# A change to a kernel

A Trainium2 kernel in raw Bass. Each change is traced through the code before it is run; then its result is given, and at the end why.

## The inputs

From the reference program:

~~~python
D_MODEL = 1024
BATCH = 1
SEQ = 512
DEPTH = 2
N_A_LAYERS = DEPTH // 2
N_B_LAYERS = DEPTH - N_A_LAYERS
SSM_EXPAND = 2
D_INNER = SSM_EXPAND * D_MODEL
SSM_HEAD_DIM = 64
SSM_HEADS = D_INNER // SSM_HEAD_DIM
SSM_GROUPS = 4
SSM_STATE = 128
CONV_WIDTH = 4
CHUNK = 256
CONV_DIM = D_INNER + 2 * SSM_GROUPS * SSM_STATE
SSM_IN_DIM = D_INNER + CONV_DIM + SSM_HEADS
MLA_HEADS = 16
QK_NOPE = 64
QK_ROPE = 32
V_HEAD = 64
Q_LORA = 384
KV_LORA = 256
ROPE_BASE = 10000.0
Q_BLOCK = 128
MLA_IN_DIM = Q_LORA + MLA_HEADS * V_HEAD
EPS = 1e-6
DEPTH_2 = 1
CHUNK_2 = 128
A_WIDTH = D_MODEL
A_HEADS = 8
A_HEAD_DIM = A_WIDTH // A_HEADS
B_WIDTH = D_MODEL
B_GROUPS = 16
B_GROUP_DIM = B_WIDTH // B_GROUPS
CONV_WIDTH_2 = 3
D_FF = ((8 * D_MODEL // 3 + 127) // 128) * 128
N_IN = 2 * A_WIDTH + 3 * B_WIDTH + 2 * D_MODEL
_drawn_inputs = setup_inputs
def setup_inputs(seed=0):
    out = dict(first_inputs(seed))
    for name, value in second_inputs(seed + 1).items():
        if name != "x":
            out[name + "_2"] = value
    return out
def setup_inputs(seed=0):
    import zlib
    import numpy as np
    out = dict(_drawn_inputs(seed))
    spreads = {}
    factors = {'g_pre': 3.906,
     'ssm_conv_b': 4.161,
     'ssm_g_out': 6.064,
     'kv_g_in': 8.0,
     'kv_g_latent': 8.0,
     'mla_g_q': 8.0,
     'g_final': 82.313,
     'sgu_norm_2': 100.375,
     'sgu_b_2': 92.041,
     'ffn2_norm_2': 20.116,
     'ssm_D': 2.926,
     'ffn1_norm_2': 8.0,
     'mix_norm_2': 3.879,
     'conv_w_2': 3.138,
     'w_proj_b_2': 3.172}
    for name, (base, spread) in spreads.items():
        noise = np.random.default_rng([zlib.crc32(name.encode()), seed]).standard_normal(out[name].shape)
        drawn = base * np.exp(spread * noise) if base else spread * noise
        out[name] = __import__('jax').numpy.asarray(drawn.astype(out[name].dtype))
    for name, factor in factors.items():
        out[name] = (out[name] * factor).astype(out[name].dtype)
    return out
~~~

## The kernel

This version passes the check below. Parts that the changes do not touch are left out, as marked.

~~~python
from collections import defaultdict
from contextlib import ExitStack
import numpy as np
import concourse.bass as bass
from concourse import mybir
F32 = mybir.dt.float32
F32R = mybir.dt.float32r
BF16 = mybir.dt.bfloat16
I32 = mybir.dt.int32
ACT = mybir.ActivationFunctionType
ALU = mybir.AluOpType
AX = mybir.AxisListType
D = 1024
S = 512
KT = D // 128
EPS = 1e-6
FT = 22
NR = 4
NS = 3
AHEAD = NS - 1
N_CONST = 16
BIG = -3.0e38
SCALE = 96 ** -0.5
MAGIC = 12582912.0
PI = float(np.float32(np.pi)) - 2e-7
OFF = [0, 512, 896, 1152]
# ... lines 27 to 32 stand in the diff
        ("sgu_norm", 8), ("conv_w2", 24), ("ffn2_norm", 8), ("final_norm", 8), ("dt_bias", 1), ("A_log", 1),
        ("inv", 1), ("sign", 1)]
def vec_columns():
    at, out = 0, {}
    for name, n in VECS:
        out[name] = (at, n)
        at += n
    return out, at
# ... lines 41 to 62 stand in the diff
    seq += [("ssm_out_a", k) for k in range(8)]
    seq += [("ssm_out_b", n) for n in range(8)]
# ... lines 65 to 69 left out
    for f in ("ffn1", "ffn2"):
# ... lines 71 to 73 left out
        if f == "ffn1":
# ... lines 75 to 78 left out
            for j in range(8):
                seq += [("mix_in", 32 + j), ("proj_a", j), ("mix_in", 40 + j), ("proj_b", j)]
            seq += [("mix_out", n) for n in range(8)]
# ... lines 82 to 95 stand in the diff
        del gates[:]
        steps.append(("tile", n, mine, side))
        for what, m in mine:
            if what == "zgate" and m % 4 == 3:
                due.append((no + 1, ("gfold", m // 4)))
                due.append((no + 2, ("gsum", m // 4)))
# ... lines 102 to 116 stand in the diff
        if n < 16:
            steps.append(("zed", n))
# ... lines 119 to 145 stand in the diff
        steps.append(("y", q))
# ... lines 147 to 152 left out
def turn_pieces():
    rest, out = 2 * np.pi, []
    for _ in range(4):
# ... lines 156 to 171 left out
    def up(self):
        self.n += 1
        return self.h
class Waits:
    def __init__(self, engine):
        self.engine = engine
        self.met = {}
    def wait_ge(self, sem, value):
        if self.met.get(sem.name, 0) < value:
            self.met[sem.name] = value
            self.engine.wait_ge(sem, value)
class Banks:
    def __init__(self):
        self.bank, self.full, self.empty, self.before, self.top = {}, {}, {}, {}, {}
    def place(self, key, bank, full, empty):
        self.bank[key], self.full[key], self.empty[key] = bank, full, empty
        self.before[key] = self.top.get(bank)
        self.top[bank] = key
class Ring:
    def __init__(self, ids):
        self.ids, self.at = ids, 0
    def next(self):
        b = self.ids[self.at % len(self.ids)]
        self.at += 1
        return b
class Squares:
    def __init__(self):
        self.slot, self.square, self.folded, self.gone = {}, {}, {}, {}
        self.n, self.turn, self.last = 0, 0, [None, None]
    def add(self, key):
        self.n += 1
        self.square[key] = self.n
# ... lines 204 to 209 left out
    def fold(self, key):
        self.folded[key] = len(self.folded) + 1
# ... lines 212 to 214 left out
def build_in(nc, dr, out, top):
    def sem(name):
        return top.enter_context(nc.semaphore(name))
    def sb(name, shape, dt=F32, stack=top):
        return stack.enter_context(nc.sbuf_tensor(name, shape, dt))
    raw = [sb(f"raw{i}", [128, 1024]) for i in range(NR)]
    wr = [sb(f"wr{i}", [128, 1024], F32R) for i in range(NS)]
    wl = [sb(f"wl{i}", [128, 1024], F32R) for i in range(NS)]
    XR = sb("XR", [128, KT, S], F32R)
    XL = sb("XL", [128, KT, S], F32R)
    H = sb("H", [128, KT, S])
    SQ = [sb(f"SQ{i}", [128, S]) for i in range(2)]
    ACC = sb("ACC", [128, S])
    TB = sb("TB", [128, S])
    RS = sb("RS", [128, S])
    cols, nv = vec_columns()
    vec = sb("vec", [128, nv])
    ident = sb("ident", [128, 128])
    ones = sb("ones", [128, 128])
    identb = sb("identb", [128, 128], BF16)
    mneg = sb("mneg", [128, 128], BF16)
    SV, SS, RN, RQ, RT, RP, GV, GW, GN = [sb(n, [128, 4]) for n in ("SV", "SS", "RN", "RQ", "RT", "RP", "GV", "GW",
                                                                     "GN")]
    gain2 = sb("gain2", [128, KT])
    PB = [top.enter_context(nc.psum_tensor(f"pb{i}", [128, S], F32)) for i in range(8)]
# ... lines 240 to 245 stand in the diff
    before = sb("before", [128, 128], F32, ph2)
    U = [sb(f"U{i}", [128, S + 3], F32, ph2) for i in range(2)]
    CV = [sb(f"CV{i}", [128, S], F32, ph2) for i in range(2)]
    XD = sb("XD", [128, 4, 4, 128], F32, ph2)
    BC = sb("BC", [128, 2, S], F32, ph2)
    CB = [sb(f"CB{i}", [128, 1280], F32, ph2) for i in range(2)]
    LL = [sb(f"LL{i}", [128, 2, 1664], F32, ph2) for i in range(2)]
    CH = sb("CH", [64, S], F32R, ph2)
    HQ = sb("HQ", [128, 128], F32R, ph2)
    DT, T1, T2, T3, CM = [sb(n, [128, 128], F32, ph2) for n in ("DT", "T1", "T2", "T3", "CM")]
    DTT = sb("DTT", [128, 4, 32], F32, ph2)
    NCT = sb("NCT", [128, 4, 32], F32, ph2)
    CMT = sb("CMT", [128, 4, 32], F32, ph2)
    negA = sb("negA", [128, 1], F32, ph2)
    prior = sb("prior", [128, 1], F32, ph2)
# ... lines 261 to 281 left out
    ph = ExitStack()
# ... lines 283 to 288 left out
    VG = sb("VG", [128, 4, 1024], F32, ph2)
# ... lines 290 to 308 left out
    def col(name, i=0):
        at = cols[name][0] + i
# ... lines 311 to 316 stand in the diff
    s_res = sem("s_res")
# ... lines 318 to 328 stand in the diff
    s_zed, s_zsilu, s_zg, s_ynorm = sem("s_zed"), sem("s_zsilu"), sem("s_zg"), sem("s_ynorm")
    s_yhi, s_ylo = sem("s_yhi"), sem("s_ylo")
    s_rotarg, s_sin, s_rot = sem("s_rotarg"), sem("s_sin"), sem("s_rot")
    s_craw, s_kr, s_krope, s_ckhi, s_cklo = [sem("s_" + n) for n in ("craw", "kr", "krope", "ckhi", "cklo")]
    s_cqhi, s_cqlo = sem("s_cqhi"), sem("s_cqlo")
    s_rk, s_tq, s_sg, s_sgs, s_v, s_vt = sem("s_rk"), sem("s_tq"), sem("s_sg"), sem("s_sgs"), sem("s_v"), sem("s_vt")
    s_qp, s_kp, s_qe, s_qt, s_kh = sem("s_qp"), sem("s_kp"), sem("s_qe"), sem("s_qt"), sem("s_kh")
# ... lines 336 to 338 left out
    s_hn, s_ga, s_gs, s_up, s_hg, s_hhi, s_hlo = [sem("s_" + n) for n in ("hn", "ga", "gs", "up", "hg", "hhi", "hlo")]
    s_vg, s_vsq, s_vgn, s_ug, s_ugg = [sem("s_" + n) for n in ("vg", "vsq", "vgn", "ug", "ugg")]
    s_mt, s_g1, s_gu, s_yahi, s_yalo = [sem("s_" + n) for n in ("mt", "g1", "gu", "yahi", "yalo")]
    s_c1, s_mid, s_cwx, s_ybhi, s_yblo = [sem("s_" + n) for n in ("c1", "mid", "cwx", "ybhi", "yblo")]
    s_e, s_es, s_proj, s_mg, s_mghi, s_mglo = [sem("s_" + n) for n in ("e", "es", "proj", "mg", "mghi", "mglo")]
    s_fin = sem("s_fin")
    seq = unit_order()
    unit = {name: i for i, name in enumerate(seq)}
    steps, last_gates, tail = ssm_steps()
    convs = [x[1] for x in steps if x[0] == "conv"]
    conv_no = {n: i for i, n in enumerate(convs)}
# ... lines 350 to 358 left out
    def whole(name, n):
# ... lines 360 to 368 stand in the diff
            for n in {"m1": ("m1", "m2"), "m2": ()}.get(s, (s,)):
# ... lines 370 to 375 left out
    bk = Banks()
# ... lines 377 to 389 stand in the diff
                    bk.place("spread x", 3, (s_spread, spreads["x"] + 1), (s_rs, 1))
# ... lines 391 to 401 left out
                    bk.place("sum " + s, 3, (s_sums, sums_no[s]), (s_sv, taken[s]))
# ... lines 403 to 408 stand in the diff
        elif what == "y":
# ... lines 410 to 415 left out
    ring = Ring([0, 1, 2])
# ... lines 417 to 421 left out
    ring = Ring([4, 5, 6, 0, 1])
# ... lines 423 to 438 left out
    ring = Ring([0, 1])
# ... lines 440 to 460 left out
    ring = Ring([0, 1, 2, 4, 5, 6])
# ... lines 462 to 464 left out
        ring = Ring([0, 1, 2, 4, 5, 6, 7])
# ... lines 466 to 490 left out
    ring, mring = Ring([0, 1, 2]), Ring([4, 5, 6, 7])
# ... lines 492 to 496 left out
    ring = Ring([0, 1, 2, 4, 5, 6, 7])
# ... lines 498 to 512 left out
    def width(j):
        return dr[seq[j][0]][seq[j][1]].shape[1]
    block = top.enter_context(nc.Block())
    @block.sync
    def _(e):
        w = Waits(e)
        for j in range(len(seq)):
            name, n = seq[j]
            if j >= NR:
# ... lines 522 to 528 stand in the diff
                w.wait_ge(s_xlo, tile_x(5, 7))
                w.wait_ge(s_sq, sq.square["mx", 7])
                e.dma_start(BB[:, :], dr["sgu_b"]).then_inc(s_bias, 16)
                e.dma_start(WS[:, :, :], dr["sgu_w"]).then_inc(s_ws, 16)
# ... lines 533 to 537 left out
    def _(e):
# ... lines 539 to 546 left out
        def opened(key):
            old = bk.before[key]
            if old is not None:
                w.wait_ge(*bk.empty[old])
            return PB[bk.bank[key]]
# ... lines 552 to 554 left out
            return e.matmul(o, l, xr, start=False, stop=last)
# ... lines 556 to 562 stand in the diff
            m.then_inc(s_sums, 1)
# ... lines 564 to 570 left out
        def tile_of(key, name, n, xr, xl, k=KT, ready=None, side=None):
# ... lines 572 to 579 stand in the diff
                m = three(o[:, :], r[:, c], l[:, c], xr[:, t, :], xl[:, t, :], t == 0, t == k - 1)
            m.then_inc(s_unit, 1)
        def ssm_side(what, *m):
            if what == "xsum":
                sums("x")
            elif what == "xscale":
# ... lines 586 to 591 stand in the diff
                o = opened("flip")
                w.wait_ge(s_dt, 1)
                w.wait_ge(s_cm, 1)
                e.transpose(o[:, 0:128], DT[:, :], ident[:, :])
                e.transpose(o[:, 128:256], CM[:, :], ident[:, :]).then_inc(s_flip, 1)
# ... lines 597 to 614 left out
        def decays(q):
            w.wait_ge(s_chh, 1)
            w.wait_ge(s_chl, 1)
            for h in (2 * q, 2 * q + 1):
# ... lines 619 to 624 stand in the diff
            w.wait_ge(s_mul, q + 1)
# ... lines 626 to 630 left out
            m.then_inc(s_y, 1)
# ... lines 632 to 639 stand in the diff
                    heads(n)
# ... lines 641 to 661 left out
        def latents():
# ... lines 663 to 673 left out
            def side(i):
                if i == 0:
                    spread("kv")
                if i == 2:
                    sums("ck")
                if i == 4:
                    spread("ck")
                if i == 8:
                    sums("cq")
# ... lines 683 to 689 stand in the diff
                    o = opened(("v", hf, i))
# ... lines 691 to 774 left out
        def ffn(f):
            name = f"ffn{f + 1}"
            def side(j):
                if f == 0 and j == 1:
                    sums("m1", 0, "m")
                    sums("m2", 4, "m")
                if f == 0 and j == READY[0]:
                    spread("both")
                if f == 0 and j == READY[0] + 2:
                    spread("first")
                if f == 1 and j == 0:
                    sums("f2")
                if f == 1 and j == READY[1]:
# ... lines 788 to 794 stand in the diff
                    r, l = take(name + "_out", 3 * c + n)
# ... lines 796 to 801 left out
        def second_mixer():
# ... lines 803 to 837 left out
            for j in range(8):
# ... lines 839 to 841 left out
                w.wait_ge(s_yblo, 8)
# ... lines 843 to 849 stand in the diff
        ffn(0)
# ... lines 851 to 855 left out
    def _(e):
# ... lines 857 to 859 left out
        def hi():
            j = n_hi[0]
            n_hi[0] += 1
            if j >= len(seq):
                return
            w.wait_ge(s_raw[j % NR], 16 * (j // NR + 1))
            if j >= NS:
                w.wait_ge(s_unit, j - NS + 1)
            e.activation(wr[j % NS][:, 0:width(j)], raw[j % NR][:, 0:width(j)], ACT.Copy).then_inc(s_hi, 1)
        def square(key, src, gain=1.0):
            i = sq.slot.get(key)
            if i is None:
                e.activation(accs[key[0]][:, :], src, ACT.Square, scale=gain).then_inc(s_sq, 1)
                return
            if sq.gone[key] is not None:
                w.wait_ge(*sq_gone(sq.gone[key]))
            e.activation(SQ[i][:, :], src, ACT.Square, scale=gain).then_inc(s_sq, 1)
# ... lines 877 to 881 left out
        def gate(what, n):
            if what == "cgate":
                i = conv_no[n]
                dst = YN[:, n - 16, :] if n < 32 else BC[:, (n - 32) // 4, :]
                w.wait_ge(s_conv, i + 1)
                if n >= 32 and n % 4:
                    w.wait_ge(s_mix, 4 * (n % 4))
                e.activation(dst, CV[i % 2][:, :], ACT.Silu).then_inc(s_silu, 1)
            elif what == "zgate":
                w.wait_ge(s_zg, n + 1)
                if n % 4 == 0 and n >= 8:
# ... lines 893 to 911 stand in the diff
                    m = e.activation(v[:, 512 * k:512 * k + 128], o[:, 128 * k:128 * k + 128], ACT.Relu,
# ... lines 913 to 921 left out
        def y_hi(t):
            w.wait_ge(s_ynorm, t + 1)
            e.activation(YR[:, t, :], YN[:, t, :], ACT.Copy).then_inc(s_yhi, 1)
        def after_residual(stage, n, session, st, gain):
            w.wait_ge(s_res, 8 * stage + n + 1)
            square((session, n), H[:, n, :])
            if gain is not None:
                x_hi(n, H[:, n, :], col(gain, n))
# ... lines 930 to 940 stand in the diff
                    e.activation(T1[:, :], T1[:, :], ACT.Exp, scale=-1.0).then_inc(s_dtexp, 1)
                elif what == "zed":
                    i = n % 2
                    w.wait_ge(s_zed, n + 1)
# ... lines 945 to 1066 left out
        def second_mixer():
            for hf in range(2):
                for k in range(4):
                    hi()
                for i in range(4):
                    part = VG[:, i, 512 * hf:512 * hf + 512]
# ... lines 1073 to 1092 left out
            for j in range(8):
# ... lines 1094 to 1100 left out
                e.activation(MG[:, 0, j, :], CW[j % 2][:, :], ACT.Copy).then_inc(s_mghi, 1)
            for n in range(8):
# ... lines 1103 to 1108 stand in the diff
        w.wait_ge(s_vec, 16)
# ... lines 1110 to 1119 stand in the diff
        attention()
# ... lines 1121 to 1124 left out
    def _(e):
# ... lines 1126 to 1128 left out
        def lo():
            j = n_lo[0]
# ... lines 1131 to 1136 stand in the diff
        def fold(*key):
            w.wait_ge(s_sq, sq.square[key])
            acc = accs[key[0]]
            if key[1] > 1:
                w.wait_ge(s_fold, sq.folded[key[0], key[1] - 1])
            i = sq.slot[key]
            e.tensor_tensor(acc[:, :], acc[:, :], SQ[i][:, :], ALU.add).then_inc(s_fold, 1)
# ... lines 1144 to 1167 left out
        def root(key, n=D):
# ... lines 1169 to 1172 left out
        def row_scale(key):
            b = bk.bank["spread " + key]
            w.wait_ge(*bk.full["spread " + key])
            e.tensor_copy(RS[:, :], PB[b][:, :]).then_inc(s_rs, 1)
        def sum_of(key, n):
            w.wait_ge(*bk.full["sum " + key])
            if key != "g0":
# ... lines 1180 to 1191 stand in the diff
            w.wait_ge(c.h, c.n)
            e.scalar_tensor_tensor(out=T1[:, :], in0=DT[:, :], scalar=-1.0, in1=DT[:, :], op0=ALU.mult,
                                   op1=ALU.max).then_inc(s_dtabs, 1)
# ... lines 1195 to 1201 stand in the diff
                e.tensor_scalar(T1[:, :], DT[:, :], negA[:, 0:1], None, ALU.mult)
                e.memset(T2[:, :], 1.0).then_inc(c.up(), 1)
                w.wait_ge(c.h, c.n)
                e.tensor_tensor_scan(CM[:, :], T2[:, :], T1[:, :], 0.0, ALU.mult, ALU.add).then_inc(s_cum, 1)
            elif what == "zgate":
                yn = YN[:, n, :]
                w.wait_ge(s_zsilu, n + 1)
                w.wait_ge(s_yn, n + 1)
                e.tensor_tensor(yn, yn, SZ[n % 2][:, :], ALU.mult).then_inc(s_zg, 1)
                if n % 4 >= 2:
                    fold(f"g{n // 4}", n % 4 - 1)
# ... lines 1213 to 1236 stand in the diff
                g, k = m
                n = S - 128 * k
                w.wait_ge(*bk.full["mix", g, k])
                e.tensor_tensor(CB[g % 2][:, OFF[k]:OFF[k] + n], PB[bk.bank["mix", g, k]][:, 0:n], tri[:, 0:n],
                                ALU.mult).then_inc(s_cb, 1)
            elif what == "tok":
# ... lines 1243 to 1249 stand in the diff
                                PB[bk.bank["tok", t]][:, :].rearrange("p (s a d) -> p s a d", s=4, a=2),
                                DTT[:, :, h:h + 2].unsqueeze(3).to_broadcast([128, 4, 2, 64]), ALU.mult).then_inc(s_xd, 1)
# ... lines 1252 to 1261 left out
        def conv(n):
            i, ch = conv_no[n], n - 16
            u, cv = U[i % 2], CV[i % 2][:, :]
            w.wait_ge(*bk.full["p", n])
            w.wait_ge(s_rs, 1)
            e.tensor_tensor(u[:, 3:3 + S], PB[bk.bank["p", n]][:, :], RS[:, :], ALU.mult).then_inc(s_u, 1)
            w.wait_ge(s_u, i + 1)
            if i >= 2:
                w.wait_ge(s_silu, i - 1)
            e.tensor_scalar(cv, u[:, 0:S], col("conv_w", 4 * ch), col("conv_b", ch), ALU.mult, ALU.add).then_inc(c.up(), 1)
            for k in range(1, 4):
                w.wait_ge(c.h, c.n)
                e.scalar_tensor_tensor(out=cv, in0=u[:, k:k + S], scalar=col("conv_w", 4 * ch + k), in1=cv, op0=ALU.mult,
                                       op1=ALU.add).then_inc(then(s_conv, k == 3), 1)
# ... lines 1276 to 1278 left out
        def residual(stage, n, key, half=False):
# ... lines 1280 to 1324 left out
            yield
# ... lines 1326 to 1342 stand in the diff
                    key = ("p", n)
                    w.wait_ge(*bk.full[key])
                    e.tensor_tensor(SZ[n % 2][:, :], PB[bk.bank[key]][:, :], RS[:, :], ALU.mult).then_inc(s_zed, 1)
# ... lines 1346 to 1569 left out
        def second_mixer():
# ... lines 1571 to 1642 left out
            for j in range(8):
# ... lines 1644 to 1657 left out
                e.tensor_tensor(MG[:, 1, j, :], m, MG[:, 0, j, :].bitcast(F32), ALU.subtract).then_inc(s_mglo, 1)
            for n in range(8):
                lo()
                residual(3, n, ("mx", n))
                after_residual(n, "f2", 6, "ffn2_norm")
# ... lines 1663 to 1677 stand in the diff
        latents()
# ... lines 1679 to 1689 left out
    def _(e):
        w = Waits(e)
# ... lines 1692 to 1739 stand in the diff
                w.wait_ge(s_spread, spreads[key])
            e.tensor_scalar(dst[:, :].bitcast(I32), GV[:, :].bitcast(I32), -0.5, float(0x5F3759DF), ALU.mult,
                            ALU.add).then_inc(c.up(), 1)
# ... lines 1743 to 1750 left out
def lhs_tiles(w, cols):
    k = w.shape[0] // 128
    w = w[:, cols].reshape(k, 128, -1, 128)
    return np.ascontiguousarray(w.transpose(2, 1, 0, 3)).reshape(w.shape[2], 128, k * 128)
# ... lines 1755 to 1758 left out
def lay_out(inputs):
# ... lines 1760 to 1767 stand in the diff
        lhs_tiles(w, np.arange(512, 1024)).reshape(4, 128, 2, 1024).transpose(0, 2, 1, 3)).reshape(8, 128, 1024)
# ... lines 1769 to 1771 left out
    f["mla_in"] = lhs_tiles(z["mla_w_in"][0], np.arange(1408))
    up = z["kv_w_up"].reshape(256, 16, 128)
    f["ukv_v"] = rows_of(np.ascontiguousarray(up[:, :, 64:]).reshape(256, 1024), 512)
    base = np.arange(16)[:, None] * 96
# ... lines 1776 to 1793 left out
    def fold(a):
        return a.reshape(-1, 128).T
# ... lines 1796 to 1812 left out
def program(nc, f):
    dr = {}
    for n, a in f.items():
        dt = I32 if n == "positions" else F32
        dr[n] = nc.dram_tensor("in_" + n, a.shape, dt, kind="ExternalInput").ap()
    out = nc.dram_tensor("out_0", (8, 128, 512), F32, kind="ExternalOutput").ap()
    for n in ("ffn1_out", "ffn2_out"):
        dr[n] = Units(dr[n])
# ... lines 1821 to 1836 left out
~~~

## The check

Each version is built for the chip and then run in the instruction-level simulator with its race detector on. The run must end, and the outputs must be finite and agree with the reference within bounds. A version can fail by a data race, a semaphore race, a deadlock, NaN or inf, wrong values, a read of memory that it has not written, or a refusal by the build. The simulator fills memory that was never written with NaN and refuses most reads of bytes that still belong to an earlier tile.

## Change 1, to the kernel above

~~~diff
--- before.py
+++ after.py
@@ -27,6 +27,7 @@
 POFF = [0, 128, 384, 768]
 TOFF = [0, 512, 1024, 896]
 READY = [3, 1]
+POOL_LO = range(3, 9)
 MLA_ORDER = [3, 4, 5, 6, 0, 1, 2, 7, 8, 9, 10]
 VECS = [("g_pre0", 8), ("g_pre1", 8), ("conv_w", 96), ("conv_b", 24), ("ssm_D", 16), ("g_out", 16),
         ("kv_g_in", 8), ("kv_g_latent", 2), ("g_q", 3), ("g_final", 8), ("ffn1_norm", 8), ("mix_norm", 8),
@@ -41,22 +42,20 @@
 def conv_units(g):
     return [32 + g, 36 + g] + [16 + 4 * g + j for j in range(4)]
 def pair_units():
-    z, out = 0, []
-    for g in range(4):
-        rest = conv_units(g + 1) if g < 3 else []
-        for j in range(4):
-            mine = []
-            for i in range(2):
-                if rest and not (i == 1 and j % 2 == 1):
-                    mine.append(rest.pop(0))
-                else:
-                    mine.append(z)
-                    z += 1
-            out.append(mine)
+    rest = [n for g in (1, 2, 3) for n in conv_units(g)]
+    out, z = [[0, 1]], 2
+    for q in range(1, 16):
+        mine = []
+        for i in range(2):
+            if rest and not (i == 1 and q in (2, 4, 6, 8)):
+                mine.append(rest.pop(0))
+            else:
+                mine.append(z)
+                z += 1
+        out.append(mine)
     return out
 def unit_order():
-    seq = [("ssm_in", 40)]
-    seq += [("ssm_in", n) for n in conv_units(0)]
+    seq = [("ssm_in", n) for n in conv_units(0)]
     for units in pair_units():
         seq += [("ssm_in", n) for n in units]
     seq += [("ssm_in", 14), ("ssm_in", 15)]
@@ -82,14 +81,14 @@
     return seq
 def ssm_steps():
     steps, due, gates, no = [], [], [], 0
-    def tile(n):
+    def tile(n, early=()):
         nonlocal no
         no += 1
         now = [x for x in due if x[0] <= no]
-        side = []
+        side = list(early)
         for x in now:
             due.remove(x)
-            side.append(x[1])
+            side.append((7, x[1]))
             if x[1][0] == "gsum":
                 due.append((no + 3, ("gscale", x[1][1])))
         mine = gates[:]
@@ -102,15 +101,13 @@
     def conv(n):
         steps.append(("conv", n))
         gates.append(("cgate", n))
-        if n < 32:
-            wait = 2 if n >= 20 else 3
-            due.append((no + wait + (n == 16), ("tok", n - 16)))
-        elif n >= 36:
+        if 20 <= n < 32:
+            due.append((no + 2, ("tok", n - 16)))
+        elif n >= 37:
             g = n - 36
-            wait = 2 if g else 3
-            due.append((no + wait, ("mix", g, 0)))
-            due.append((no + wait, ("mix", g, 1)))
-            due.append((no + wait + 1, ("mix", g, 2)))
+            due.append((no + 2, ("mix", g, 0)))
+            due.append((no + 2, ("mix", g, 1)))
+            due.append((no + 3, ("mix", g, 2)))
             due.append((no + 4, ("mix", g, 3)))
     def unit(n):
         tile(n)
@@ -119,27 +116,37 @@
             gates.append(("zgate", n))
         else:
             conv(n)
-    early = conv_units(0)
-    tile(40)
-    due.append((2, ("xsum",)))
-    due.append((3, ("xscale",)))
-    tile(early[0])
-    tile(early[1])
+    tile(32)
+    steps.append(("dtraw", 0))
+    tile(36, [(4, ("xsum",))])
     steps.append(("dt", 0))
-    gates.append(("dtsum", 0))
-    due.append((6, ("prior",)))
-    conv(early[0])
-    conv(early[1])
-    due.append((7, ("flip",)))
-    for n in early[2:]:
-        unit(n)
+    tile(16, [(1, ("xscale",))])
+    conv(32)
+    tile(17, [(6, ("prior",))])
+    conv(36)
+    tile(18, [(6, ("flip",))])
+    conv(16)
+    tile(19, [(5, ("mix", 0, 0)), (5, ("mix", 0, 1))])
     steps.append(("decay", 0))
+    conv(17)
+    tile(0, [(3, ("mix", 0, 2)), (3, ("mix", 0, 3)), (4, ("tok", 0))])
+    conv(18)
+    steps.append(("decay", 1))
+    steps.append(("mul", 0))
+    tile(1, [(6, ("tok", 1))])
+    steps.append(("zed", 0))
+    conv(19)
+    steps.append(("zed", 1))
+    steps.append(("y", 0))
+    due += [(9, ("tok", 2)), (10, ("tok", 3))]
+    gates.append(("zgate", 0))
     for q, (one, two) in enumerate(pair_units()):
         if q == 0:
-            unit(one)
+            continue
+        if q == 2:
+            gates.append(("zgate", 1))
         steps.append(("mul", q))
-        if q > 0:
-            unit(one)
+        unit(one)
         if q < 15:
             steps.append(("decay", q + 1))
         unit(two)
@@ -240,6 +247,7 @@
     ph = ExitStack()
     YN = sb("YN", [128, 16, S], F32, ph)
     SZ = [sb(f"SZ{i}", [128, S], F32, ph) for i in range(2)]
+    DW = sb("DW", [128, KT, 32], F32, ph)
     ph2 = ExitStack()
     tri = sb("tri", [128, S], F32, ph2)
     pick = sb("pick", [64, 32], F32R, ph2)
@@ -311,6 +319,7 @@
         return vec[:, at:at + 1]
     s_raw = [sem(f"s_raw{i}") for i in range(NR)]
     s_x = [sem(f"s_x{i}") for i in range(KT)]
+    s_dw = sem("s_dw")
     s_vec, s_pos, s_bias, s_ws, s_out = sem("s_vec"), sem("s_pos"), sem("s_bias"), sem("s_ws"), sem("s_out")
     s_hi, s_lo, s_unit = sem("s_hi"), sem("s_lo"), sem("s_unit")
     s_xhi, s_xlo = sem("s_xhi"), sem("s_xlo")
@@ -318,11 +327,12 @@
     s_sq, s_fold, s_sums, s_sv = sem("s_sq"), sem("s_fold"), sem("s_sums"), sem("s_sv")
     s_groot, s_root, s_spread, s_rs, s_vroot = [sem("s_" + n) for n in ("groot", "root", "spread", "rs", "vroot")]
     s_const, s_warm = sem("s_const"), sem("s_warm")
+    s_xsq, s_xpart, s_xall = sem("s_xsq"), sem("s_xpart"), sem("s_xall")
     a_step, v_step, g_step = Chain(sem("s_act_step")), Chain(sem("s_dve_step")), Chain(sem("s_pool_step"))
-    s_dtev, s_dtabs, s_dtexp, s_dtrec, s_dtrelu, s_dt = [sem("s_dt" + n) for n in ("ev", "abs", "exp", "rec", "relu", "")]
+    s_dww, s_dtraw, s_dtev, s_dtabs, s_dtexp, s_dt = [sem("s_dt" + n) for n in ("w", "raw", "ev", "abs", "exp", "")]
     s_nega, s_cum, s_prior, s_pv = sem("s_nega"), sem("s_cum"), sem("s_prior"), sem("s_pv")
-    s_cm, s_hq, s_chh, s_chl = sem("s_cm"), sem("s_hq"), sem("s_chh"), sem("s_chl")
-    s_flip, s_nct = sem("s_flip"), sem("s_nct")
+    s_cm, s_cml, s_hq, s_chh, s_chl = [sem("s_" + n) for n in ("cm", "cml", "hq", "chh", "chl")]
+    s_flip, s_nct, s_cmt = sem("s_flip"), sem("s_nct"), sem("s_cmt")
     s_u, s_conv, s_silu = sem("s_u"), sem("s_conv"), sem("s_silu")
     s_mix, s_cb, s_tok, s_xd = sem("s_mix"), sem("s_cb"), sem("s_tok"), sem("s_xd")
     s_dec, s_ll, s_mul, s_y, s_yn = sem("s_dec"), sem("s_ll"), sem("s_mul"), sem("s_y"), sem("s_yn")
@@ -360,9 +370,9 @@
         return s_unit, unit[name, n] + 1
     def tile_x(stage, t):
         return 8 * stage + t + 1
-    sizes = {"x": 8, "g0": 4, "g1": 4, "g2": 4, "g3": 4, "kv": 8, "ck": 2, "cq": 3, "m1": 8, "m2": 8, "mx": 8, "f2": 8,
+    sizes = {"g0": 4, "g1": 4, "g2": 4, "g3": 4, "kv": 8, "ck": 2, "cq": 3, "m1": 8, "m2": 8, "mx": 8, "f2": 8,
              "fin": 8}
-    accs = {n: TB if n in ("g1", "g3", "m2") else ACC for n in sizes}
+    accs = {n: TB if n in ("g1", "g3", "m2") else ACC for n in ("x", *sizes)}
     sq = Squares()
     for s in sizes:
         for c in range(sizes[s]):
@@ -377,13 +387,13 @@
     ring, tring, cring = Ring([0, 1, 4, 5, 6, 7]), Ring([2, 3]), Ring([4, 5])
     for what, n, *more in steps:
         if what == "tile":
-            if n == 33:
+            if n == 0:
                 ring, tring = Ring([0, 1]), Ring([2, 7])
             if n == 14:
                 tring = Ring([2])
-            empty = (s_dtev, 1) if n == 40 else (s_zed, n + 1) if n < 16 else (s_u, conv_no[n] + 1)
+            empty = (s_zed, n + 1) if n < 16 else (s_u, conv_no[n] + 1)
             bk.place(("p", n), ring.next(), whole("ssm_in", n), empty)
-            for side, *m in more[1]:
+            for _, (side, *m) in more[1]:
                 if side == "xsum":
                     bk.place("sum x", 3, (s_sums, sums_no["x"]), (s_sv, taken["x"]))
                 elif side == "xscale":
@@ -403,6 +413,8 @@
                 elif side == "gscale":
                     s = f"g{m[0]}"
                     bk.place("spread " + s, tring.next(), (s_spread, spreads[s] + 1), (s_ynorm, 4 * m[0] + 4))
+        elif what == "dtraw":
+            bk.place("dt", 2, (s_dtraw, 1), (s_dtev, 1))
         elif what == "decay":
             for h in (2 * n, 2 * n + 1):
                 bk.place(("decay", h), cring.next(), (s_dec, h + 1), (s_ll, h + 1))
@@ -522,7 +534,7 @@
                 w.wait_ge(s_lo, j - NR + 1)
             e.dma_start(raw[j % NR][:, 0:width(j)], dr[name][n]).then_inc(s_raw[j % NR], 16)
             if j == 0:
-                for t in range(KT):
+                for t in range(0, KT, 2):
                     e.dma_start(H[:, t, :], dr["x"][t]).then_inc(s_x[t], 16)
             if j == unit["ffn1_out", 23] + AHEAD + NR:
                 w.wait_ge(*whole("ffn1_out", 23))
@@ -556,7 +568,11 @@
         def sums(key, at=0, bank=None):
             b = "sum " + (key if bank is None else bank)
             o = opened(b) if at == 0 else PB[bk.bank[b]]
-            w.wait_ge(s_fold, sq.folded[key, sizes[key] - 1])
+            if key == "x":
+                w.wait_ge(s_const, 3)
+                w.wait_ge(s_xall, 1)
+            else:
+                w.wait_ge(s_fold, sq.folded[key, sizes[key] - 1])
             for i in range(4):
                 m = e.matmul(o[:, at + i:at + i + 1], accs[key][:, 128 * i:128 * i + 128], ones[:, 0:1], start=True,
                              stop=True)
@@ -572,8 +588,8 @@
             o = opened(key)
             r, l = take(name, n)
             for t in range(k):
-                if t == k - 1 and side is not None:
-                    side()
+                if side is not None:
+                    side(t)
                 if ready is not None:
                     w.wait_ge(ready[0], ready[1] + t + 1)
                 c = slice(128 * t, 128 * t + 128)
@@ -586,6 +602,7 @@
                 spread("x")
             elif what == "prior":
                 o = opened("prior")
+                w.wait_ge(s_const, N_CONST)
                 w.wait_ge(s_cum, 1)
                 e.matmul(o[:, 0:1], before[:, :], CM[:, 127:128], start=True, stop=True).then_inc(s_prior, 1)
             elif what == "flip":
@@ -619,6 +636,15 @@
                 o = opened(("decay", h))
                 e.matmul(o[:, :], pick[:, h:h + 1].to_broadcast([64, 128]), CH[:, :], start=True,
                          stop=True).then_inc(s_dec, 1)
+        def step_sizes():
+            o = opened("dt")
+            w.wait_ge(s_dww, 1)
+            for t in range(KT):
+                w.wait_ge(s_x[t], 16)
+                for q in range(4):
+                    m = e.matmul(o[32 * q:32 * q + 32, 0:128], DW[:, t, :], H[:, t, 128 * q:128 * q + 128], start=t == 0,
+                                 stop=t == KT - 1)
+            m.then_inc(s_dtraw, 1)
         def heads(q):
             j = q % 4
             y = opened(("y", q))
@@ -632,8 +658,10 @@
         def first_mixer():
             for what, n, *more in steps:
                 if what == "tile":
-                    tile_of(("p", n), "ssm_in", n, XR, XL, ready=(s_xlo, 0) if n == 40 else None,
-                            side=lambda: [ssm_side(*x) for x in more[1]])
+                    tile_of(("p", n), "ssm_in", n, XR, XL, ready=(s_xlo, 0) if n == 32 else None,
+                            side=lambda t: [ssm_side(*x) for at, x in more[1] if at == t])
+                elif what == "dtraw":
+                    step_sizes()
                 elif what == "decay":
                     decays(n)
                 elif what == "y":
@@ -683,7 +711,7 @@
                 if i == 10:
                     spread("cq")
             for i, n in enumerate(MLA_ORDER):
-                tile_of(("mi", n), "mla_in", n, XR, XL, ready=(s_xlo, 16), side=lambda: side(i))
+                tile_of(("mi", n), "mla_in", n, XR, XL, ready=(s_xlo, 16), side=lambda t: side(i) if t == 7 else None)
             w.wait_ge(s_cklo, 2)
             for hf in range(2):
                 for i in range(4):
@@ -788,7 +816,7 @@
                     spread("f2")
             for j in range(2 * FT):
                 tile_of((name, j % 2, j // 2), name + "_in", FT * (j % 2) + j // 2, XR, XL,
-                        ready=(s_xlo, 32 if f == 0 else 48), side=lambda: side(j))
+                        ready=(s_xlo, 32 if f == 0 else 48), side=lambda t: side(j) if t == 7 else None)
             for c in range(KT):
                 o = opened((name, 2, c))
                 for n in range(3):
@@ -843,7 +871,6 @@
                 tile_of(("proj", j, 1), "proj_b", j, YB[:, 0], YB[:, 1])
             for n in range(8):
                 tile_of(("mx", n), "mix_out", n, MG[:, 0], MG[:, 1], ready=(s_mglo, 0))
-        w.wait_ge(s_const, N_CONST)
         first_mixer()
         latents()
         attention()
@@ -893,19 +920,28 @@
                     w.wait_ge(s_sums, sums_no[f"g{n // 4 - 2}"])
                 square((f"g{n // 4}", n % 4), YN[:, n, :])
         def side(what, *m):
-            if what == "prior":
+            if what == "flip":
+                w.wait_ge(*bk.full["flip"])
+                e.activation(DTT[:, :, :].rearrange("p a b -> p (a b)"), PB[3][:, 0:128], ACT.Copy)
+                e.activation(CMT[:, :, :].rearrange("p a b -> p (a b)"), PB[3][:, 128:256], ACT.Copy).then_inc(s_cmt, 1)
+            elif what == "prior":
                 w.wait_ge(s_cm, 1)
                 e.activation(HQ[:, :], CM[:, :], ACT.Copy).then_inc(s_hq, 1)
                 w.wait_ge(s_hq, 1)
                 for q in range(4):
                     o = e.activation(CH[0:32, 128 * q:128 * q + 128], HQ[32 * q:32 * q + 32, :].bitcast(F32), ACT.Copy)
                 o.then_inc(s_chh, 1)
+                w.wait_ge(s_cml, 1)
+                for q in range(4):
+                    o = e.activation(CH[32:64, 128 * q:128 * q + 128], T1[32 * q:32 * q + 32, :], ACT.Copy)
+                o.then_inc(s_chl, 1)
         def decays(q):
             for h in (2 * q, 2 * q + 1):
                 v = LL[q % 2][:, h % 2, :]
                 o = PB[bk.bank["decay", h]]
                 w.wait_ge(*bk.full["decay", h])
                 w.wait_ge(s_nct, 1)
+                w.wait_ge(s_cmt, 1)
                 if q >= 2:
                     w.wait_ge(s_y, q - 1)
                 for k in range(4):
@@ -930,11 +966,11 @@
         def first_mixer():
             for what, n, *more in steps:
                 if what == "tile":
-                    if n != 40:
+                    if n != 32:
                         hi()
                     for x in more[0]:
                         gate(*x)
-                    for x in more[1]:
+                    for _, x in more[1]:
                         side(*x)
                 elif what == "dt":
                     w.wait_ge(s_dtabs, 1)
@@ -1103,6 +1139,9 @@
                 hi()
                 after_residual(3, n, "f2", 6, "ffn2_norm")
         e.dma_start(vec[:, :], dr["vec"]).then_inc(s_vec, 16)
+        e.dma_start(DW[:, :, :], dr["dt_w"]).then_inc(s_dw, 16)
+        for t in range(1, KT, 2):
+            e.dma_start(H[:, t, :], dr["x"][t]).then_inc(s_x[t], 16)
         w.wait_ge(s_warm, 1)
         e.activation(RQ[:, :], RQ[:, :], ACT.Square)
         hi()
@@ -1110,10 +1149,11 @@
         for t in range(KT):
             w.wait_ge(s_x[t], 16)
             x_hi(t, H[:, t, :], col("g_pre0", t))
+        for i in range(5):
+            if i == 1:
+                hi()
+            e.activation((SQ + CV + [TB])[i][:, :], H[:, 3 + i, :], ACT.Square).then_inc(s_xsq, 1)
         hi()
-        hi()
-        for t in range(KT):
-            square(("x", t), H[:, t, :])
         e.activation(negA[:, :], col("A_log"), ACT.Exp).then_inc(c.up(), 1)
         first_mixer()
         latents()
@@ -1131,6 +1171,9 @@
             n_lo[0] += 1
             if j >= len(seq):
                 return
+            if j in POOL_LO:
+                return
+            w.wait_ge(s_lo, j)
             w.wait_ge(s_hi, j + 1)
             e.tensor_tensor(wl[j % NS][:, 0:width(j)], raw[j % NR][:, 0:width(j)],
                             wr[j % NS][:, 0:width(j)].bitcast(F32), ALU.subtract).then_inc(s_lo, 1)
@@ -1180,12 +1223,12 @@
                 w.wait_ge(s_groot, rooted[key][1] - 1)
             e.tensor_scalar(GV[:, :], PB[bk.bank["sum " + key]][:, 0:4], 1.0 / n, EPS, ALU.mult, ALU.add).then_inc(s_sv, 1)
         def softplus():
-            b = PB[bk.bank["p", 40]]
-            w.wait_ge(*bk.full["p", 40])
+            b = PB[bk.bank["dt"]]
+            w.wait_ge(*bk.full["dt"])
             w.wait_ge(s_rs, 1)
             for q in range(4):
                 r, k = slice(32 * q, 32 * q + 32), slice(128 * q, 128 * q + 128)
-                m = e.tensor_tensor(DT[r, :], b[r, k], RS[r, k], ALU.mult)
+                m = e.tensor_tensor(DT[r, :], b[r, 0:128], RS[r, k], ALU.mult)
             m.then_inc(s_dtev, 1)
             w.wait_ge(s_dtev, 1)
             e.tensor_scalar(DT[:, :], DT[:, :], col("dt_bias"), None, ALU.add).then_inc(c.up(), 1)
@@ -1195,7 +1238,24 @@
             w.wait_ge(s_dtexp, 1)
             e.tensor_scalar(T2[:, :], T1[:, :], 2.0, None, ALU.add).then_inc(c.up(), 1)
             w.wait_ge(c.h, c.n)
-            e.reciprocal(T3[:, :], T2[:, :]).then_inc(s_dtrec, 1)
+            e.reciprocal(T3[:, :], T2[:, :]).then_inc(c.up(), 1)
+            w.wait_ge(c.h, c.n)
+            e.tensor_tensor(T1[:, :], T1[:, :], T3[:, :], ALU.mult).then_inc(c.up(), 1)
+            e.tensor_scalar(DT[:, :], DT[:, :], 0.0, None, ALU.max)
+            w.wait_ge(c.h, c.n)
+            e.tensor_tensor(T2[:, :], T1[:, :], T1[:, :], ALU.mult).then_inc(c.up(), 1)
+            w.wait_ge(c.h, c.n)
+            e.tensor_scalar(T3[:, :], T2[:, :], 1.0 / 13, None, ALU.mult).then_inc(c.up(), 1)
+            for k in range(5, 0, -1):
+                w.wait_ge(c.h, c.n)
+                e.scalar_tensor_tensor(out=T3[:, :], in0=T3[:, :], scalar=1.0 / (2 * k + 1), in1=T2[:, :], op0=ALU.add,
+                                       op1=ALU.mult).then_inc(c.up(), 1)
+            w.wait_ge(c.h, c.n)
+            e.scalar_tensor_tensor(out=T3[:, :], in0=T3[:, :], scalar=1.0, in1=T1[:, :], op0=ALU.add,
+                                   op1=ALU.mult).then_inc(c.up(), 1)
+            w.wait_ge(c.h, c.n)
+            e.scalar_tensor_tensor(out=DT[:, :], in0=T3[:, :], scalar=2.0, in1=DT[:, :], op0=ALU.mult,
+                                   op1=ALU.add).then_inc(s_dt, 1)
         def gate(what, n):
             if what == "dtsum":
                 w.wait_ge(s_dt, 1)
@@ -1213,24 +1273,14 @@
         def side(what, *m):
             if what == "xsum":
                 root("x")
-            elif what == "xscale":
-                row_scale("x")
             elif what == "prior":
                 w.wait_ge(*bk.full["prior"])
                 e.tensor_copy(prior[:, :], PB[3][:, 0:1]).then_inc(s_pv, 1)
                 w.wait_ge(s_pv, 1)
                 e.tensor_scalar(CM[:, :], CM[:, :], prior[:, 0:1], None, ALU.add).then_inc(s_cm, 1)
-                w.wait_ge(s_hq, 1)
-                e.tensor_tensor(T1[:, :], CM[:, :], HQ[:, :].bitcast(F32), ALU.subtract).then_inc(c.up(), 1)
-                w.wait_ge(c.h, c.n)
-                for q in range(4):
-                    o = e.tensor_copy(CH[32:64, 128 * q:128 * q + 128], T1[32 * q:32 * q + 32, :])
-                o.then_inc(s_chl, 1)
             elif what == "flip":
                 w.wait_ge(*bk.full["flip"])
                 o = PB[3]
-                e.tensor_copy(DTT[:, :, :].rearrange("p a b -> p (a b)"), o[:, 0:128])
-                e.tensor_copy(CMT[:, :, :].rearrange("p a b -> p (a b)"), o[:, 128:256])
                 e.tensor_scalar(NCT[:, :, :].rearrange("p a b -> p (a b)"), o[:, 128:256], -1.0, None,
                                 ALU.mult).then_inc(s_nct, 1)
             elif what == "mix":
@@ -1243,7 +1293,7 @@
                 t = m[0]
                 j, h = t % 4, 2 * t
                 w.wait_ge(*bk.full["tok", t])
-                w.wait_ge(s_nct, 1)
+                w.wait_ge(s_cmt, 1)
                 if t >= 4:
                     w.wait_ge(s_y, t - 3)
                 e.tensor_tensor(XD[:, :, j, :].rearrange("p s (a d) -> p s a d", a=2),
@@ -1326,17 +1376,17 @@
         def first_mixer():
             for what, n, *more in steps:
                 if what == "tile":
-                    if n != 40:
+                    if n != 32:
                         for x in more[0]:
                             gate(*x)
                         lo()
-                    for x in more[1]:
+                    for _, x in more[1]:
                         side(*x)
                 elif what == "dt":
+                    row_scale("x")
                     softplus()
-                    w.wait_ge(c.h, c.n)
-                    w.wait_ge(s_dtrec, 1)
-                    e.tensor_scalar(DT[:, :], DT[:, :], 0.0, None, ALU.max).then_inc(s_dtrelu, 1)
+                    gate("dtsum", 0)
+                    w.wait_ge(s_const, N_CONST)
                 elif what == "conv":
                     conv(n)
                 elif what == "zed":
@@ -1663,15 +1713,26 @@
         e.memset(RQ[:, :], 0.0).then_inc(s_warm, 1)
         lo()
         w.wait_ge(s_vec, 16)
-        w.wait_ge(s_const, N_CONST)
         for i in range(2):
             e.memset(U[i][:, 0:3], 0.0).then_inc(c.up(), 1)
         for t in range(KT):
             x_lo(0, t, H[:, t, :], col("g_pre0", t))
         lo()
+        w.wait_ge(s_xsq, 2)
+        e.tensor_tensor(SQ[0][:, :], SQ[0][:, :], SQ[1][:, :], ALU.add).then_inc(c.up(), 1)
+        w.wait_ge(s_xsq, 3)
+        w.wait_ge(c.h, c.n)
+        e.tensor_tensor(SQ[0][:, :], SQ[0][:, :], CV[0][:, :], ALU.add).then_inc(c.up(), 1)
+        w.wait_ge(s_xsq, 4)
+        w.wait_ge(c.h, c.n)
+        e.tensor_tensor(SQ[0][:, :], SQ[0][:, :], CV[1][:, :], ALU.add).then_inc(c.up(), 1)
+        w.wait_ge(s_xpart, 1)
+        w.wait_ge(c.h, c.n)
+        e.tensor_tensor(ACC[:, :], ACC[:, :], SQ[0][:, :], ALU.add).then_inc(c.up(), 1)
+        w.wait_ge(s_xsq, 5)
+        w.wait_ge(c.h, c.n)
+        e.tensor_tensor(ACC[:, :], ACC[:, :], TB[:, :], ALU.add).then_inc(s_xall, 1)
         lo()
-        for t in range(1, KT):
-            fold("x", t)
         w.wait_ge(a_step.h, 1)
         e.tensor_scalar(negA[:, :], negA[:, :], -1.0, None, ALU.mult).then_inc(c.up(), 1)
         first_mixer()
@@ -1692,48 +1753,53 @@
         c = g_step
         e.memset(ident[:, :], 0.0).then_inc(s_const, 1)
         e.memset(ones[:, :], 1.0).then_inc(s_const, 1)
-        e.memset(tri[:, :], 1.0).then_inc(s_const, 1)
-        e.memset(identb[:, :], 0.0).then_inc(s_const, 1)
-        e.memset(before[:, :], 0.0).then_inc(s_const, 1)
-        e.memset(mneg[:, :], 0.0).then_inc(s_const, 1)
-        e.memset(pick[:, :].bitcast(F32), 0.0).then_inc(s_const, 1)
-        w.wait_ge(s_const, 7)
+        w.wait_ge(s_const, 2)
         e.affine_select(out=ident[:, :], in_=ident[:, :], compare_op=ALU.not_equal, fill=1.0, base=0,
                         pattern=[[-1, 128]], channel_multiplier=1).then_inc(s_const, 1)
+        g = cols["g_pre0"][0]
+        w.wait_ge(s_vec, 16)
+        w.wait_ge(s_dw, 16)
+        e.tensor_tensor(DW[:, :, :], DW[:, :, :], vec[:, g:g + KT].unsqueeze(2).to_broadcast([128, KT, 32]),
+                        ALU.mult).then_inc(s_dww, 1)
+        w.wait_ge(s_x[0], 16)
+        e.tensor_tensor(ACC[:, :], H[:, 0, :], H[:, 0, :], ALU.mult).then_inc(c.up(), 1)
+        for t in (1, 2):
+            part = CB[0][:, 512 * (t - 1):512 * t]
+            w.wait_ge(s_x[t], 16)
+            e.tensor_tensor(part, H[:, t, :], H[:, t, :], ALU.mult).then_inc(c.up(), 1)
+            w.wait_ge(c.h, c.n)
+            e.tensor_tensor(ACC[:, :], ACC[:, :], part, ALU.add).then_inc(c.up() if t == 1 else s_xpart, 1)
+        e.memset(tri[:, :], 1.0).then_inc(s_const, 1)
+        e.memset(before[:, :], 0.0).then_inc(s_const, 1)
+        e.memset(pick[:, :].bitcast(F32), 0.0).then_inc(s_const, 1)
+        e.memset(identb[:, :], 0.0).then_inc(s_const, 1)
+        e.memset(mneg[:, :], 0.0).then_inc(s_const, 1)
+        w.wait_ge(s_const, 8)
+        e.affine_select(out=tri[:, :], in_=tri[:, :], compare_op=ALU.is_ge, fill=0.0, base=0, pattern=[[1, S]],
+                        channel_multiplier=-1).then_inc(s_const, 1)
+        e.affine_select(out=pick[:, :], in_=pick[:, :].bitcast(F32), compare_op=ALU.not_equal, fill=1.0, base=0,
+                        pattern=[[-1, 32]], channel_multiplier=1).then_inc(s_const, 1)
+        for i, d in enumerate((32, 64, 96)):
+            w.wait_ge(s_const, 10 + i)
+            e.affine_select(out=before[:, :], in_=before[:, :], compare_op=ALU.not_equal, fill=1.0, base=-d,
+                            pattern=[[1, 128]], channel_multiplier=-1).then_inc(s_const, 1)
+        e.affine_select(out=pick[:, :], in_=pick[:, :].bitcast(F32), compare_op=ALU.not_equal, fill=1.0, base=-32,
+                        pattern=[[-1, 32]], channel_multiplier=1).then_inc(s_const, 1)
         e.affine_select(out=identb[:, :], in_=identb[:, :], compare_op=ALU.not_equal, fill=1.0, base=0,
                         pattern=[[-1, 128]], channel_multiplier=1).then_inc(s_const, 1)
-        e.affine_select(out=tri[:, :], in_=tri[:, :], compare_op=ALU.is_ge, fill=0.0, base=0, pattern=[[1, S]],
-                        channel_multiplier=-1).then_inc(s_const, 1)
-        for i, d in enumerate((32, 64, 96)):
-            if i:
-                w.wait_ge(s_const, 10 + i)
-            e.affine_select(out=before[:, :], in_=before[:, :], compare_op=ALU.not_equal, fill=1.0, base=-d,
-                            pattern=[[1, 128]], channel_multiplier=-1).then_inc(s_const, 1)
         e.affine_select(out=mneg[:, :], in_=mneg[:, :], compare_op=ALU.is_ge, fill=BIG, base=0, pattern=[[-1, 128]],
                         channel_multiplier=1).then_inc(s_const, 1)
-        e.affine_select(out=pick[:, :], in_=pick[:, :].bitcast(F32), compare_op=ALU.not_equal, fill=1.0, base=0,
-                        pattern=[[-1, 32]], channel_multiplier=1).then_inc(s_const, 1)
-        w.wait_ge(s_const, 15)
-        e.affine_select(out=pick[:, :], in_=pick[:, :].bitcast(F32), compare_op=ALU.not_equal, fill=1.0, base=-32,
-                        pattern=[[-1, 32]], channel_multiplier=1).then_inc(s_const, 1)
         def mul(o, a, b):
             w.wait_ge(c.h, c.n)
             e.tensor_tensor(o[:, :], a[:, :], b[:, :], ALU.mult).then_inc(c.up(), 1)
-        w.wait_ge(s_dtrec, 1)
-        e.tensor_tensor(T1[:, :], T1[:, :], T3[:, :], ALU.mult).then_inc(c.up(), 1)
-        mul(T2, T1, T1)
-        w.wait_ge(c.h, c.n)
-        e.tensor_scalar(T3[:, :], T2[:, :], 1.0 / 13, None, ALU.mult).then_inc(c.up(), 1)
-        for k in range(5, 0, -1):
-            w.wait_ge(c.h, c.n)
-            e.tensor_scalar(T3[:, :], T3[:, :], 1.0 / (2 * k + 1), None, ALU.add).then_inc(c.up(), 1)
-            mul(T3, T3, T2)
-        w.wait_ge(c.h, c.n)
-        e.tensor_scalar(T3[:, :], T3[:, :], 1.0, 2.0, ALU.add, ALU.mult).then_inc(c.up(), 1)
-        mul(T3, T3, T1)
-        w.wait_ge(s_dtrelu, 1)
-        w.wait_ge(c.h, c.n)
-        e.tensor_tensor(DT[:, :], T3[:, :], DT[:, :], ALU.add).then_inc(s_dt, 1)
+        for j in POOL_LO:
+            if j == 5:
+                w.wait_ge(s_hq, 1)
+                e.tensor_tensor(T1[:, :], CM[:, :], HQ[:, :].bitcast(F32), ALU.subtract).then_inc(s_cml, 1)
+            w.wait_ge(s_lo, j)
+            w.wait_ge(s_hi, j + 1)
+            e.tensor_tensor(wl[j % NS][:, 0:width(j)], raw[j % NR][:, 0:width(j)],
+                            wr[j % NS][:, 0:width(j)].bitcast(F32), ALU.subtract).then_inc(s_lo, 1)
         for key, dst in (("g0", GN), ("g1", GN), ("g2", GN), ("g3", GN), ("ck", RT), ("cq", GN)):
             w.wait_ge(s_sv, taken[key])
             if key in ("g1", "g2", "g3"):
@@ -1760,8 +1826,8 @@
     z = {n: np.asarray(a) for n, a in inputs.items()}
     f = {}
     w = z["ssm_w_in"][0]
-    dtc = np.tile(np.arange(5120, 5152), 4)
-    f["ssm_in"] = lhs_tiles(w, np.concatenate([np.arange(5120), dtc]))
+    f["ssm_in"] = lhs_tiles(w, np.arange(5120))
+    f["dt_w"] = np.ascontiguousarray(w[:, 5120:5152].reshape(8, 128, 32).transpose(1, 0, 2))
     w = z["ssm_w_out"][0]
     f["ssm_out_a"] = rows_of(w[:, 0:512], 512)
     f["ssm_out_b"] = np.ascontiguousarray(
~~~

### Trace

1. Hunks in diff order.
- `POOL_LO = range(3, 9)`; `pair_units` and `unit_order` drop unit 40 and reorder the units.
- `ssm_steps`: sides become pairs (t, side). The new opening is tiles 32, 36, 16, 17, 18, 19, 0, 1 with steps "dtraw", "dt", early mixes and tokens.
- `DW` is [128,8,32]. New semaphores are `s_dw`, `s_xsq`, `s_xpart`, `s_xall`, `s_dww`, `s_dtraw`, `s_cml`, `s_cmt`.
- Bank placement: rings switch at n == 0, and "dt" goes to bank 2.
- Sync loads the even x tiles; ACT loads `DW` and the odd x tiles.
- PE: `sums("x")` waits on `s_xall`; `tile_of` calls `side(t)`; `step_sizes` is new; the `N_CONST` wait moves to "prior".
- ACT: "flip" copies DTT and CMT out of bank 3; "prior" also writes CH[32:64].
- DVE: x sum over ACC, SQ, CV, TB; whole softplus; "flip" keeps only NCT.
- Pool: constants reordered, `DW` scaled, three squares, lo parts 3 to 8, the T1 subtraction.
- Host: `dt_w` replaces the 41st unit.

2. Constants. Pool counts ident and ones (2), the ident select (3), five memsets (8), tri (9), pick (10), before (11, 12, 13), pick (14), identb (15), mneg (16). That equals `N_CONST = 16`. The second and third `before` selects wait for 11 and 12. The second pick select follows the wait for 12, so the first pick select at 10 has landed. `sums("x")` needs ones, and Pool itself waited for 2 before producing 3. This closes.

3. Is `dt_w` laid out as `DW` expects? `w[:, 5120:5152].reshape(8,128,32).transpose(1,0,2)` is (128, 8, 32), matching `DW[:, t, :]` as a K=128, M=32 stationary operand. Output rows 32q..32q+31 with columns 0:128 hold token block q, and `softplus` reads `b[r, 0:128]` with `RS[r, k]`. The four outputs start at partitions 0, 32, 64 and 96, one quadrant each, so `start=t == 0` clears separate zero regions, as the Trainium skill's PSUM page describes. Pool scales `DW` after `s_vec` and `s_dw` reach 16, and PE waits for `s_dww` and each `s_x[t]`.

4. Space: DW adds 1024 bytes. The visible buffers up to it are raw, wr, wl 40960, XR/XL/H 49152, SQ/ACC/TB/RS 10240, vec 1028, small tables 1712, YN and SZ 36864, giving 139956, then 140980 with DW. The second group printed adds 66720, total 207700 of about 212,800 bytes, leaving about 5,100. Lines 261 to 281 are left out, so the full total cannot be formed.

5. The x sum. ACT writes SQ0, SQ1, CV0, CV1, TB with H3..H7 squared, and `s_xsq` counts 1 to 5. DVE waits 2, 3, 4, 5 before each reader. Pool makes H0..H2 in ACC and raises `s_xpart` to 1. All eight tiles are included. CB[0] as Pool scratch precedes the constants from tri on, and DVE waits for `N_CONST` in step "dt" before writing CB.

6. Could the lo parts deadlock? `hi` has done units 0, 1, 2 before the mixer; tiles 36, 16, 17, 18, 19 do 3, 4, 5, 6, 7. Pool does lo 3 at `s_hi` 4, lo 4 at 5, then waits for `s_hq`, which needs "prior" in PE tile 17 (unit 3, lo 3 available). ACT raises `s_hq` in its tile 17 side, after hi 5. Pool then raises `s_cml`, and ACT writes CH[32:64]. No cycle. DVE `lo` returns for 3..8 and waits `s_lo` ≥ 9 for unit 9, so increments stay ordered.

7. Softplus: the T1, T2, T3 steps wait on `c.h`, DT's max is followed by many waited DVE instructions before its read, and `s_dt` comes from the last one. The Pool T1 subtraction reads CM after `s_hq`, which ACT raised after `s_cm`. Nothing is left open here.

8. Bank 3 after "flip". PE writes it with `e.transpose(o[:, 128:256], ...)` and raises `s_flip`. It now has two readers. ACT copies `PB[3][:, 0:128]` and `PB[3][:, 128:256]`, raising `s_cmt` on the second. DVE reads `o[:, 128:256]` into NCT and raises `s_nct`. Both wait only for `bk.full["flip"]`. Question: are the two reads ordered? Nothing on either side waits on the other, so ACT and DVE may read one bank and quadrant together. The Trainium skill's PSUM page lists that as a collision, reads against reads included.

9. Who writes bank 3 next? Placement order: tile 18 places "flip" in 3, then tile 19 has sides `(5, ("mix", 0, 0)), (5, ("mix", 0, 1))`. `tring` is still `Ring([2, 3])`, since it first changes at n == 0. With one ring turn per mix, mix (0,0) takes bank 2 after "dt", and mix (0,1) takes bank 3 after "flip". PE's `opened` waits `bk.empty["flip"]`. That placement is in unprinted, unchanged lines 391 to 401. It holds one (semaphore, value) pair written when DVE alone read the bank; `s_cmt` did not exist, so the pair cannot be `s_cmt`. The DVE signal after its old reads was `s_nct`.

10. Does another wait cover ACT's copies? ACT order in tile 18 is hi (unit 6), `gate("cgate", 36)` (silu 2), then side "flip". Mix (0,1) consumes conv outputs 32 and 36, silu count 2, which precedes the copies. PE's tile 19 is unit 5: it needs lo 5, by Pool, which needs `s_hi` 6, from ACT's tile 17. hi 6 and silu 2 also precede the flip copies. DVE's `s_nct` follows only `s_flip` and its own earlier work. `s_cmt` is waited for in DVE's "tok" and ACT's decays, both later than mix (0,1). The exact waits in PE's mix branch (597 to 614) are left out and unchanged, so none can name `s_cmt`.

11. Result of that chain: mix (0,1) writes 384 columns of bank 3, covering 0:256, while ACT's two copies of the same bytes may still be pending. In the old version DVE made all three reads before `s_nct`, which closed it.

12. Remaining places: banks for tiles are 0, 1, 4, 5, 6, 7, then 0, 1; decays use 4 and 5, after tiles 16 and 17, whose `s_u` empties stand. DTT consumers wait `s_cmt`, and NCT consumers wait `s_nct`. `HQ` and `CH` writers precede `s_chh` and `s_chl`, which decays wait for.

13. Weighing. Space, counts, layouts and progress hold on the printed lines. The fault is on bank 3: ACT's new reads have no edge to PE's overwrite by mix (0,1), and none to DVE's read of the same bank. The remaining doubt is the unprinted placement of "flip". The forecast is a data race report around the flip copies.

Verdict before the run: it fails with a data race (chance of passing: 13 in 100).

### Result

The version failed with a data race.

~~~text
PsumBankConflict: PSUM bank conflict (core 0): Activation READ(pb3) and the earlier DVE READ(pb3) both use PSUM bank 3, partitions 0-31, and nothing orders them: the earlier instruction is DVE instruction #67 and engine Activation is only synchronized with DVE instructions through #66.
Prior Instruction I-12067 : DVE TensorScalarPtr wait:S[s_flip]>=1 out=[dt.float32@NCT_set:[[128, 128], [1, 128]]] in=[dt.float32@pb3_set+128:[[512, 128], [1, 128]], -1] op0=AluOpType.mult reverse0=False op1=AluOpType.bypass reverse1=False apply_transpose=False is_tensor_scalar_addr=False is_scalar_tensor_tensor=False is_tensor_tensor_scan=False negate_second_output=False  update:S[s_nct]++1
Current Instruction I-9751 : ACT Activation wait:S[s_flip]>=1 out=[dt.float32@DTT_set:[[128, 128], [1, 128]]] in=[dt.float32@pb3_set:[[512, 128], [1, 128]], 0, 1, 0] func=ActivationFunctionType.Copy 
~~~

## Trying a fix

Step 8 found it: DVE #67 is the NCT read of `pb3`, ACT's DTT copy is the other reader, and both wait only for `s_flip`. A `s_cmt` wait before DVE's read orders them, and makes `s_nct`, likely PE's signal, cover ACT's copies too.

~~~diff
--- before.py
+++ after.py
@@ -1281,4 +1281,5 @@
             elif what == "flip":
                 w.wait_ge(*bk.full["flip"])
+                w.wait_ge(s_cmt, 1)
                 o = PB[3]
                 e.tensor_scalar(NCT[:, :, :].rearrange("p a b -> p (a b)"), o[:, 128:256], -1.0, None,
~~~

ACT's copies need `s_flip` and earlier DVE work only, so the new wait closes no cycle. `s_nct` then follows all three reads. The risk is a hidden deadlock: tile 19 holds bank 7 until `conv(19)`, after tile 1, while mix (0,3) in tile 0 likely draws bank 7 from `Ring([2, 7])`, and DVE waits for that mix before `conv(19)`. That rests on unprinted placement, so the outcome is about even. Chance of passing: 50 in 100.

The patched version deadlocked.

~~~text
DeadlockException: Deadlock detected!
simulate(): machine quiescent with 42 timeline(s) still parked — deadlock:
  core 0 I-12098: parked on SemWait { wait: SyncWait { sync_type: semaphore, id: 162, ant_name: Some("s_mix"), wait_mode: sem_ge_imm, wait_value: Some(4), wait_reg: None }, receive_overhead_ns: 7 }
  core 0 I-12100: parked on DeviceAcquire { device: Engine { engine: DVE, component: WAIT_STAGE }, role: OTHER, parts: DeviceParts { mask: 65535, mode: 0 } }
  core 0 I-12102: parked on DeviceAcquire { device: Engine { engine: DVE, component: WAIT_STAGE }, role: OTHER, parts: DeviceParts { mask: 65535, mode: 0 } }
  core 0 I-12104: parked on DeviceAcquire { device: Engine { engine: DVE, component: WAIT_STAGE }, role: OTHER, parts: DeviceParts { mask: 65535, mode: 0 } }
[cut]
~~~

### A second try, on top of the first

The first fault is gone; one it hid now shows. DVE is parked on `s_mix` ≥ 4, the fourth mix of group 0, in tile 0; the message is cut before PE. Tiles 32, 36, 16, 17, 18, 19 take banks 0, 1, 4, 5, 6, 7. At `n == 0` the change starts `Ring([2, 7])`, so mix (0,2) likely draws 2 and mix (0,3) draws 7. PE then waits for tile 19's `s_u` ≥ 6, which `conv(19)` raises only after tile 1, while DVE waits for the mix: a cycle. A repair has to keep bank 7 unused until `conv(19)`. Switching `tring` at tile 33, the first after it, leaves (0,3) and token 1 in bank 3 and keeps all later draws as the change had them.

~~~diff
--- before.py
+++ after.py
@@ -389,5 +389,7 @@
         if what == "tile":
             if n == 0:
-                ring, tring = Ring([0, 1]), Ring([2, 7])
+                ring = Ring([0, 1])
+            if n == 33:
+                tring = Ring([2, 7])
             if n == 14:
                 tring = Ring([2])
~~~

Mixes (0,2) and (0,3) then follow (0,0) and (0,1) in banks 2 and 3, whose `s_cb` counts 1 and 2 DVE gives in tile 19. Tokens 0 and 1 follow those mixes. Token 2 comes in tile 33 and draws bank 2, token 3 bank 7, after `conv(19)`. The remaining risk is a third fault further on, or an unprinted placement that uses bank 3 early; neither has printed evidence. Chance of passing: 77 in 100.

The patched version passed the check.

The first try's run no longer reports the bank 3 conflict; the last shows both hunks passing together, not run on a chip. The patch cures both faults, giving up the overlap of ACT's and DVE's reads and the early `tring` switch. The draws of banks 7 and 3 and the release by `s_nct` are guesses at left-out lines. The deadlock message is cut before any PE wait, so PE's wait for tile 19's `s_u` is inferred as well; that moving the switch lets the run end bears it out. "A repair has to keep bank 7 unused until `conv(19)`" is too strict: draining tile 19 before DVE waits for mix (0,3) would break the same cycle. "ACT's copies need `s_flip` and earlier DVE work only" is false: `hi` in tile 18 also waits for `s_raw` and `s_unit`, and the "prior" side before it waits for Pool's `s_cml`.

## Why change 1 failed

The rule goes by bank and quadrant, reads against reads included, as the Trainium skill's PSUM page states. Before the change, one DVE queue made all three reads. For the second fault: a bank's old tile must be drained before the draining engine waits for the bank's next occupant.

A chip's results could be wrong: the same page measures colliding ScalarE and VectorE reads with error 1004 and mostly wrong data, with less of it wrong for smaller reads. Whether these short reads would overlap there was not run.

The trace in hindsight. The forecast was right. Step 8 decided it, and step 13 repeats it beside the overwrite by mix (0,1). That overwrite, in steps 9 to 11, rests on left-out placement and PE lines, and the race message does not report it. Step 13's claim that "progress" holds is false: the first try's run deadlocked in tile 0, where step 9 had noted the ring's change at n == 0 but did not follow it to mix (0,3) and bank 7. The patched version moves that switch to n == 33 and passed. The byte total 207700 and the constant count 16 recount correctly.

To carry over. When one of several PSUM reads moves to another engine, check that the engines are ordered per bank and quadrant even for reads of disjoint columns, and that the bank's release covers the last reader. When a bank ring is switched earlier, check that the tile still held in the new bank is drained before the same engine waits for the new occupant.
